# A change to a kernel

A Trainium2 kernel in Tile. Each change is traced through the code before it is run; then its result is given, and at the end why.

## The inputs

From the reference program:

~~~python
D_MODEL = 2048
BATCH = 1
SEQ = 512
DEPTH = 1
CHUNK = 64
PLE_DIM = 256
EPS = 1e-6
ATT_HEAD_DIM = 64
ATT_WIDTH = D_MODEL // 2
ATT_HEADS = ATT_WIDTH // ATT_HEAD_DIM
BAND_CHUNKS = 9
MAX_REL_DIST = 256
GLA_HEADS = 4
GLA_WIDTH = D_MODEL // 2
GLA_DV = GLA_WIDTH // GLA_HEADS
GLA_KEY_WIDTH = GLA_WIDTH // 2
GLA_DK = GLA_KEY_WIDTH // GLA_HEADS
GLA_GATE_RANK = 16
GLA_GATE_TAU = 16.0
MIX_WIDTH = ATT_WIDTH + GLA_WIDTH
IN_SPLITS = (ATT_WIDTH, ATT_WIDTH, ATT_WIDTH,
             GLA_KEY_WIDTH, GLA_KEY_WIDTH,
             GLA_WIDTH, GLA_WIDTH,
             GLA_GATE_RANK)
IN_PROJ_WIDTH = sum(IN_SPLITS)
D_FF = 5632
CONV_WIDTH = 3
kernel_name = "hybrid_chunked_attn_gla_convffn_ple"
_drawn_inputs = setup_inputs
def setup_inputs(seed: int = 0) -> dict:
    key = jax.random.key(seed)
    ks = jax.random.split(key, 20)
    f32 = jnp.float32
    def nrm(k, shape, scale):
        return jax.random.normal(k, shape, f32) * scale
    def gain(k, shape):
        return 1.0 + 0.05 * jax.random.normal(k, shape, f32)
    return {
        "x": nrm(ks[0], (BATCH, SEQ, D_MODEL), 1.0),
        "p": nrm(ks[1], (DEPTH, BATCH, SEQ, PLE_DIM), 1.0),
        "norm_mix_w": gain(ks[2], (DEPTH, D_MODEL)),
        "w_in": nrm(ks[3], (DEPTH, D_MODEL, IN_PROJ_WIDTH), D_MODEL ** -0.5),
        "att_rel_bias": nrm(ks[4], (DEPTH, ATT_HEADS, 2 * MAX_REL_DIST + 1), 0.3),
        "w_gla_gate_up": nrm(ks[5], (DEPTH, GLA_GATE_RANK, GLA_KEY_WIDTH), GLA_GATE_RANK ** -0.5),
        "b_gla_gate": nrm(ks[6], (DEPTH, GLA_KEY_WIDTH), 0.5),
        "gla_norm_w": gain(ks[7], (DEPTH, GLA_DV)),
        "w_out": nrm(ks[8], (DEPTH, MIX_WIDTH, D_MODEL), MIX_WIDTH ** -0.5),
        "norm_ffn_w": gain(ks[9], (DEPTH, D_MODEL)),
        "w_ffn_up": nrm(ks[10], (DEPTH, D_MODEL, 2 * D_FF), D_MODEL ** -0.5),
        "w_ffn_conv": nrm(ks[11], (DEPTH, CONV_WIDTH, 2 * D_FF), CONV_WIDTH ** -0.5),
        "b_ffn_conv": nrm(ks[12], (DEPTH, 2 * D_FF), 0.02),
        "w_ffn_down": nrm(ks[13], (DEPTH, D_FF, D_MODEL), D_FF ** -0.5),
        "norm_ple_w": gain(ks[14], (DEPTH, D_MODEL)),
        "w_ple_gate": nrm(ks[15], (DEPTH, D_MODEL, D_MODEL), D_MODEL ** -0.5),
        "w_ple_proj": nrm(ks[16], (DEPTH, PLE_DIM, D_MODEL), PLE_DIM ** -0.5),
        "final_norm_w": gain(ks[17], (D_MODEL,)),
    }
def setup_inputs(seed=0):
    import zlib
    import numpy as np
    out = dict(_drawn_inputs(seed))
    spreads = {}
    factors = {'gla_norm_w': 2.707, 'b_ffn_conv': 4.21, 'norm_ple_w': 21.289, 'att_rel_bias': 3.219}
    for name, (base, spread) in spreads.items():
        noise = np.random.default_rng([zlib.crc32(name.encode()), seed]).standard_normal(out[name].shape)
        drawn = base * np.exp(spread * noise) if base else spread * noise
        out[name] = __import__('jax').numpy.asarray(drawn.astype(out[name].dtype))
    for name, factor in factors.items():
        out[name] = (out[name] * factor).astype(out[name].dtype)
    return out
~~~

## The kernel

This version passes the check below. Parts that the changes do not touch are left out, as marked.

~~~python
from contextlib import ExitStack
import concourse.bass as bass
import concourse.tile as tile
from concourse import mybir
from concourse.masks import make_identity
from concourse._compat import with_exitstack
F32 = mybir.dt.float32
F32R = mybir.dt.float32r
I32 = mybir.dt.int32
AF = mybir.ActivationFunctionType
ALU = mybir.AluOpType
P = 128
T = 512
D = 2048
KD = D // P
CHUNK = 64
NCH = T // CHUNK
TT = T // P
EPS = 1e-6
DFF = 5632
FB = DFF // P
CHUNKS = (16, 14, 14)
TAU = 16.0
NEG = -1.0e30
OPS = ("R11", "R21", "R22", "N1", "T3", "N2", "T4")
PRODUCTS = {"P1": ("L11", "R11", "A"), "P2": ("L12", "R21", "B"), "P6": ("S2", "N2", "A"), "P5": ("S1", "N1", "C"),
            "P7": ("S3", "T3", "A"), "P3": ("S4", "R22", "C"), "P4": ("L22", "T4", "A"),
            "PP": ("L11", None, None)}
PLAIN = ("P1", "P2", "P6", "P5", "P7", "P3", "P4")
HALVES = ("P1", "P2", "P6", "P7", "P4", "P5", "P3")
RINGS = {"wr": ("r0", "r1", "r2"), "wh": ("h0", "h1", "h2"), "wl": ("l0", "l1", "l2")}
FRONT_RINGS = {"u": ("u0", "u1"), "c": ("c0",), "x": ("r6",)}
BACK_RINGS = {"u": ("u2", "u3", "u0", "u1"), "c": ("c1", "c2", "c0"), "x": ("x0", "x1")}
PAIR_TAGS = ("r3", "r4", "r5", "r6", "r7", "u0", "u1", "c0")
LATE = ("c1", "x0", "x1", "u2", "u3", "c2", "r8")
@with_exitstack
def encoder_block(ctx: ExitStack, tc: tile.TileContext, A, out):
    nc = tc.nc
    PSUM = bass.MemoryType.PSUM
    cp = ctx.enter_context(tc.tile_pool(name="const", bufs=1))
    tp = ctx.enter_context(tc.tile_pool(name="tmp", bufs=1))
    pg = ctx.enter_context(tc.tile_pool(name="pages", bufs=1))
    dp = ctx.enter_context(tc.tile_pool(name="dram", bufs=1, space=bass.MemoryType.DRAM))
    hctx = ExitStack()
    hp = hctx.enter_context(tc.tile_pool(name="h", bufs=1))
    pctx = ExitStack()
    pm = pctx.enter_context(tc.tile_pool(name="pm", bufs=4, space=PSUM))
    pa = pctx.enter_context(tc.tile_pool(name="pa", bufs=4, space=PSUM))
    class InOrder:
        def __init__(self, engine):
            self.engine, self.on = engine, False
        def __getattr__(self, name):
            f = getattr(self.engine, name)
            def call(*args, **kw):
                ins = f(*args, **kw)
                if self.on:
                    tc.keep_in_program_order(ins)
                return ins
            return call
    vec, act, ten = InOrder(nc.vector), InOrder(nc.scalar), InOrder(nc.tensor)
    ident = cp.tile([P, P], F32, name="ident")
    make_identity(nc, ident)
    ones = cp.tile([P, P], F32, name="ones")
    nc.gpsimd.memset(ones, 1.0)
    epst = cp.tile([P, 1], F32, name="epst")
    nc.gpsimd.memset(epst, EPS)
    warm = cp.tile([P, 1], F32, name="warm")
    pw = pa.tile([P, T], F32, tag="aux", name="pw")
    for _ in range(11):
        nc.tensor.matmul(pw[:, :P], ones, ones, start=True, stop=True)
    acc = cp.tile([P, T], F32, name="acc")
    rb = cp.tile([P, T], F32, name="rb")
    rtok = cp.tile([P, TT], F32, name="rtok")
    cw = cp.tile([P, 2 * FB, 4], F32, name="cw")
    counts = {}
    rings = dict(RINGS)
    def use_rings(new):
        rings.update(new)
        for ring in new:
            counts[ring] = 0
    def page(ring, name, dt=F32, shape=(P, 1024)):
        tags = rings[ring]
        i = counts.get(ring, 0)
        counts[ring] = i + 1
        tag = tags[i % len(tags)]
        return page_pool(tag).tile(list(shape), dt, tag=tag, name=name)
    late = []
    def page_pool(tag):
        return late[0] if tag in LATE else pg
    aux = [lambda name: pa.tile([P, T], F32, tag="aux", name=name)]
    def psum_mm(name):
        return pm.tile([P, T], F32, tag="mm", name=name)
    def psum_aux(name):
        return aux[0](name)
# ... lines 95 to 98 left out
        hi, lo = page("wh", name + "_h", F32R), page("wl", name + "_l", F32R)
# ... lines 100 to 110 left out
    def mm3(po, whi, wlo, act, start, stop):
        nc.tensor.matmul(po, whi, act[:, 0, :], start=start, stop=False)
        nc.tensor.matmul(po, whi, act[:, 1, :], start=False, stop=False)
        nc.tensor.matmul(po, wlo, act[:, 0, :], start=False, stop=stop)
    def proj(po, srcs, acts, name, order=None):
        nk = len(acts)
        order = list(order or range(nk))
        per = 8
        tiles = {}
        for i, kt in enumerate(order):
            h = kt // per
            if h not in tiles:
                tiles[h] = srcs[h] if isinstance(srcs[h], tuple) else wtile(srcs[h], f"{name}_{h}")
            hi, lo = tiles[h]
            o = (kt % per) * P
            mm3(po, hi[:, o:o + P], lo[:, o:o + P], acts[kt], i == 0, i == nk - 1)
    def split(dst, src):
        nc.scalar.activation(dst[:, 0, :], src, AF.Copy)
        nc.vector.tensor_tensor(dst[:, 1, :], src, dst[:, 0, :].bitcast(F32), ALU.subtract)
    def split_scaled(dst, src, col):
        nc.scalar.activation(dst[:, 0, :], src, AF.Copy, scale=col)
        nc.vector.scalar_tensor_tensor(dst[:, 1, :], src, col, dst[:, 0, :].bitcast(F32), ALU.mult, ALU.subtract)
    def sq_acc(src, first, cl=slice(0, T)):
        if first:
            act.activation(acc[:, cl], src, AF.Square)
        else:
            s = tp.tile([P, T], F32, tag="sq", name="sq")[:, cl]
            act.activation(s, src, AF.Square)
            vec.tensor_tensor(acc[:, cl], acc[:, cl], s, ALU.add)
    def rstd_tok(parts, n, dst):
# ... lines 141 to 146 left out
        w = tp.tile([P, 4 * TT], F32, tag="tok", name="tok", bufs=2)
# ... lines 148 to 154 left out
    def rstd_bc(rt):
        nt = rt.shape[1]
        dg = tp.tile([P, T], F32, tag="dg", name="dg")
        for t in range(nt):
            vec.tensor_scalar(dg[:, t * P:(t + 1) * P], ident, rt[:, t:t + 1], None, ALU.mult)
        pb = psum_aux("pb")[:, :nt * P]
        ten.matmul(pb, ones, dg[:, :nt * P], start=True, stop=True)
        return pb
    def rstd_wide(ones_r, parts, n, dst, a):
        c = parts[0].shape[1]
        ms = psum_aux("msw")[:, :c]
        for i, q in enumerate(parts):
            ten.matmul(ms, ones_r, q, start=i == 0, stop=i == len(parts) - 1)
        act.activation(dst, ms, AF.Ln, scale=1.0 / n, bias=epst)
        t = tp.tile([P, T], F32, tag="dg", name="nwt")[:, :c]
        vec.tensor_scalar(a, ms, 1.0 / n, EPS, ALU.mult, ALU.add)
        act.activation(dst, dst, AF.Exp, scale=-0.5)
        vec.tensor_tensor(t, dst, dst, ALU.mult)
        vec.scalar_tensor_tensor(t, t, -0.5, a, ALU.mult, ALU.mult)
        vec.scalar_tensor_tensor(dst, t, 1.5, dst, ALU.add, ALU.mult)
    def slot(i, name, dt=F32R):
        return hp.tile([P, 2, T], dt, tag=f"h{i}", name=name)
    pairs = [pg.tile([P, 2, T], F32, tag=t, name=f"pair_{t}") for t in PAIR_TAGS]
    def xslot(i, name):
        return pairs[i % 8][:, i // 8, :]
    cols = cp.tile([P, 4 * KD + 6], F32, name="cols")
# ... lines 181 to 183 left out
    h1 = []
    first = xslot(0, "x0_0")
    nc.scalar.dma_start(first, A["x"][0])
    nc.scalar.dma_start(cols, A["cols"])
    nc.scalar.activation(warm, ones[:, 0:1], AF.Copy)
    def load_input(kt):
        xt = xslot(kt, f"x0_{kt}") if kt else first
        if kt:
            nc.sync.dma_start(xt, A["x"][kt])
        h = slot(kt, f"h1_{kt}")
        split_scaled(h, xt, nmix[:, kt:kt + 1])
        h1.append(h)
        return xt
    def vproj(src, c, evict, first=False, between=None, then=None):
        ps = [psum_mm(f"v{c}_{t}") for t in range(TT)]
        for kp in range(KD // 2):
            xs = []
            if first and kp > 0:
                xs.append(load_input(2 * kp))
            hi, lo = wtile(src[c, kp], f"wv{c}_{kp}", 2 if first and kp < 2 else 1,
                           (lambda: xs.append(load_input(0))) if first and kp == 0 else None)
            if first:
                xs.append(load_input(2 * kp + 1))
                sq_acc(xs[0], kp == 0)
# ... lines 208 to 225 left out
    def first_stats():
        rstd_tok([acc], D, rtok)
        nc.scalar.activation(rb, rstd_bc(rtok), AF.Copy)
    xa, xb = [], []
    def scratch(name, shape):
        return dp.tile(list(shape), F32, name=name)
    def operand_scratch(name, kb):
        n = (min(4, kb), kb - 4)
        return {(op, g): dp.tile([P, n[g] * 256], F32, name=f"{name}_{op}{g}") for op in OPS for g in range(2)}
    def store_operand(xd, op, k, src):
        c = k % 4 * 256
        nc.sync.dma_start(xd[op, k // 4][:, c:c + 256], src)
# ... lines 238 to 241 left out
        def store(*names):
            for op in names if xd else ():
                store_operand(xd, op, k, ops[op])
# ... lines 245 to 254 left out
    X_TAGS = [(op, g) for op in ("R11", "R21", "N2", "N1", "T3", "R22", "T4") for g in range(2)]
    def xtile(op, g, name, dt=F32R):
        pool = xa[0] if X_TAGS.index((op, g)) < 6 else xb[0]
        return pool.tile([P, 2, 1024], dt, tag=f"{op}{g}", name=name)
# ... lines 259 to 262 left out
    def aux_bank(name):
        nbank[0] += 1
        return pp_.tile([P, T], F32, tag=aux_tags[nbank[0] % len(aux_tags)], name=name)
    class Stage:
        def __init__(self, name, units, kb, xd, weights, after, sums, edge, last=PLAIN, begin=None, begin_at=0,
# ... lines 268 to 279 left out
            if single:
                self.groups = [[u] for u in self.units]
                return
            self.units[0].first = True
            for i in range(2):
                self.units[i].head = i
                self.units[n - 2 + i].last = i
            self.groups = [self.units[:2]] + [[u] for u in self.units[2:-2]] + [self.units[-2:]]
        def load(self, op, g):
            w = self.n[g] * 256
            t = xtile(op, g, f"{self.name}_{op}{g}")
            self.x[op, g] = t
            nc.sync.dma_start(t[:, 1, :w].bitcast(F32), self.xd[op, g][:, :w])
        def split(self, op, g, body=True, tails=(0, 1)):
            w = self.n[g] * 256
            t = self.x[op, g]
            raw = t[:, 1, :w]
            if body:
                act.activation(t[:, 0, :w], raw.bitcast(F32), AF.Copy)
                vec.tensor_tensor(raw, raw.bitcast(F32), t[:, 0, :w].bitcast(F32), ALU.subtract)
            if self.chained and g == 1:
                for i in tails:
                    c, src = slice(512 + 256 * i, 768 + 256 * i), self.tail[i][op]
                    act.activation(t[:, 0, c], src, AF.Copy)
                    vec.tensor_tensor(t[:, 1, c], src, t[:, 0, c].bitcast(F32), ALU.subtract)
    NEEDS = {"dma": ("L11", "L12", "S1", "S2*", "S3", "L22"), "dve": ("L11", "L12", "L21", "L22", "S1*", "S2*"),
             "memory": ("L11", "L12", "S2", "S1", "S3", "S4", "L22"),
             "s3": ("L11", "L12", "L21", "L22", "S1*", "S2*")}
    class Unit:
        def __init__(self, stage, u, order, sums):
            self.stage, self.u, self.order, self.sums = stage, u, order, sums
            self.first, self.head, self.last = False, None, None
            self.w, self.tag = {}, {}
            if sums == "memory":
# ... lines 314 to 328 left out
    def raw_page(unit, name):
        unit.tag[name] = free.pop(0)
        t = page_pool(unit.tag[name]).tile([P, 1024], F32, tag=unit.tag[name], name=name.lower())
        unit.w[name] = t
        return t
    def made_page(unit, name):
        wanted.remove((unit, name + "*"))
        return raw_page(unit, name)
# ... lines 337 to 358 left out
    def sum_begin(unit, name):
        q = {"S1": "L21", "S3": "L21", "S2": "L11", "S4": "L12"}[name]
        sumd[unit, name] = scratch(f"{unit.stage.name}{unit.u}_{name}", (P, 1152))[:, :unit.stage.kb * P]
        tc.keep_in_program_order(nc.sync.dma_start(sumd[unit, name], unit.stage.weights(unit.u, q)))
    def sum_add(unit, name):
        q = {"S1": "L22", "S3": "L11", "S2": "S1", "S4": "S2"}[name]
        tc.keep_in_program_order(nc.gpsimd.dma_start(
            sumd[unit, name], sumd[unit, q] if q[0] == "S" else unit.stage.weights(unit.u, q), accum_op=ALU.add))
    def sum_chores(units):
        todo = [(u, name) for u in units for name in ("S1", "S3", "S2", "S4")]
        def chore(i):
            if i < len(todo):
                sum_begin(*todo[i])
            if 2 <= i < len(todo) + 2:
                sum_add(*todo[i - 2])
        return [lambda i=i: chore(i) for i in range(len(todo) + 2)]
    def used(unit, name):
        unit.uses[name] -= 1
        if unit.uses[name] == 0:
            free.append(unit.tag[name])
            issue()
# ... lines 380 to 406 left out
    def prep(i, own=None):
        prep_low(prep_high(i, own))
# ... lines 409 to 428 left out
        hi, lo = own or (page("wh", "wh", F32R), page("wl", "wl", F32R))
# ... lines 430 to 432 left out
    def prep_low(p):
        if p:
            unit, key, hi, lo, raw = p
            vec.tensor_tensor(lo, raw, hi.bitcast(F32), ALU.subtract)
            used(unit, key)
    banks = [f"b{i}" for i in range(3)]
    def bank(name):
        tag = banks.pop(0)
        return tag, pp_.tile([P, T], F32, tag=tag, name=name)
    def product(unit, prod, at=None, between=None):
# ... lines 443 to 449 left out
        hi, lo = unit.w[prod]
# ... lines 451 to 460 left out
    def collect(unit, prod):
        if prod == "PP":
            return
        b = PRODUCTS[prod][2]
        tag, t = unit.banks[b]
        t = t[:, 0:256]
        unit.left[b] -= 1
        if unit.left[b] == 0:
            banks.append(tag)
        if unit.o is None:
            unit.o = page("u", "u").rearrange("p (s t) -> p s t", s=2)
        quarter, sign = {"P1": ("C11", 1), "P2": ("C11", 1), "P6": ("C12", 1), "P5": ("C22", -1),
                         "P7": ("C22", -1), "P3": ("C12", 1), "P4": ("C21", -1)}[prod]
        s, h = int(quarter[1]) - 1, int(quarter[2]) - 1
        dst = unit.o[:, s, 256 * h:256 * h + 256]
        if quarter not in unit.have:
            unit.have.add(quarter)
            act.activation(dst, t, AF.Copy, scale=float(sign))
        else:
            vec.tensor_tensor(dst, dst, t, ALU.add if sign > 0 else ALU.subtract)
        unit.parts[quarter] -= 1
        if unit.last is not None and unit.stage.quarter and unit.parts[quarter] == 0:
            unit.stage.quarter(unit, quarter)
# ... lines 484 to 488 left out
    def load_x(src, unit):
        unit.xs = page("c", "xs").rearrange("p (s t) -> p s t", s=2)
        nc.sync.dma_start(unit.xs, src[unit.u])
    def residual(dst, unit):
        vec.tensor_tensor(unit.xs, unit.o, unit.xs, ALU.add)
        nc.sync.dma_start(dst[unit.u], unit.xs)
    def squares(unit, at, c=slice(0, T)):
        def square(s):
            if unit.first and s == 0:
                act.activation(acc[:, c], unit.xs[:, s, c], AF.Square)
            else:
                sqt[unit, s] = tp.tile([P, T], F32, tag="sq", name="sq")[:, c]
                act.activation(sqt[unit, s], unit.xs[:, s, c], AF.Square)
        def add(s):
            if (unit, s) in sqt:
                vec.tensor_tensor(acc[:, c], acc[:, c], sqt[unit, s], ALU.add)
        return [(at + i, k, lambda f=f, s=s: f(s)) for i, k, f, s in ((0, 2, square, 0), (1, 1, add, 0), (1, 2, square, 1),
                                                                      (2, 1, add, 1))]
    sqt = {}
    def weighted(col, unit):
        m = unit.u
        for s in range(2):
            act.activation(unit.o[:, s, :], unit.xs[:, s, :], AF.Copy, scale=col[:, m + 8 * s:m + 8 * s + 1])
# ... lines 512 to 520 left out
            def add():
                vec.tensor_tensor(unit.xs[:, s, c], unit.o[:, s, c], unit.xs[:, s, c], ALU.add)
            def scale():
                act.activation(unit.o[:, s, c], unit.xs[:, s, c], AF.Copy, scale=col[:, m + 8 * s:m + 8 * s + 1])
            def parts():
                if name == "C12":
                    vec.tensor_tensor(t["N1"], a0, a1, ALU.subtract)
                    vec.scalar_tensor_tensor(t["N2"], t["N1"], -1.0, b1, ALU.mult, ALU.subtract)
                    vec.tensor_tensor(t["T3"], b1, a1, ALU.subtract)
                if name == "C21":
                    vec.scalar_tensor_tensor(t["T4"], t["N2"], -1.0, b0, ALU.mult, ALU.subtract)
# ... lines 532 to 534 left out
    def after_norm(dst, xd, col):
        def after(unit):
            if unit.last is not None:
                return [(1, 0, lambda: nc.sync.dma_start(dst[unit.u], unit.xs))] + squares(unit, 6 + unit.last * 2)
            return [(0, 1, lambda: residual(dst, unit)), (1, 2, lambda: weighted(col, unit)),
                    (2, 1, lambda: store_pair(xd, unit.u, unit.o[:, 0, :], unit.o[:, 1, :]))] + squares(unit, 3)
        return after
    def after_add(dst):
        return lambda unit: [({0: 2, 1: 8}.get(unit.head, 0), 1, lambda: residual(dst, unit))]
    rb2 = rb[:, None, :].broadcast_to([P, 2, T])
    held = {}
    def after_up(unit):
        f = unit.u
        def scale():
            vec.tensor_tensor(unit.o, unit.o, rb2, ALU.mult)
            unit.c = page("c", "cv").rearrange("p (s t) -> p s t", s=2)
        def tap(s, j):
            blk = s * FB + f
            u, c = unit.o[:, s, :], unit.c[:, s, :]
            if j == 2:
                act.activation(c, u, AF.Identity, scale=cw[:, blk, 2:3], bias=cw[:, blk, 3:4])
            else:
                d = 2 - j
                vec.scalar_tensor_tensor(c[:, d:], u[:, :T - d], cw[:, blk, j:j + 1], c[:, d:], ALU.mult, ALU.add)
        def gate():
            g = unit.c[:, 1, :]
            vec.tensor_tensor(g, unit.c[:, 0, :], g, ALU.mult)
        def join():
            ci, k, second = unit.slot
            if second:
                store_pair(gd[ci], k, held[0], unit.c[:, 1, :])
            else:
                held[0] = unit.c[:, 1, :]
# ... lines 568 to 570 left out
    def load_gate(unit):
        load_x(streams[3], unit)
        unit.pp = page("x", "ppl").rearrange("p (s t) -> p s t", s=2)
        nc.sync.dma_start(unit.pp, ppd[unit.u].rearrange("s p t -> p s t"))
    def weigh_block(u, xs, s):
        act.activation(xs[:, s, :], xs[:, s, :], AF.Copy, scale=nfin[:, u + 8 * s:u + 8 * s + 1])
    def after_gate(unit):
        o, xs = unit.o, unit.xs
        return [(0, 1, lambda: vec.tensor_tensor(o, o, rb2, ALU.mult)),
                (0, 2, lambda: act.activation(o, o, AF.Sigmoid)),
                (1, 1, lambda: vec.tensor_tensor(o, o, unit.pp, ALU.mult)),
                (2, 1, lambda: vec.tensor_tensor(xs, xs, o, ALU.add)),
                (3, 3, lambda: weigh_block(unit.u, xs, 0)), (4, 2, lambda: weigh_block(unit.u, xs, 1)),
                (5, 0, lambda: nc.sync.dma_start(x3d[unit.u], xs))] + squares(unit, 2)
# ... lines 585 to 587 left out
    order, f0, slots = [], 0, {}
# ... lines 589 to 599 left out
        u.slot = slots[u.u]
    h1d = operand_scratch("h1", 8)
    vad, ond = scratch("vad", (8, P, TT, P)), scratch("ond", (4, P, 2, T))
    ps_, early = [], []
    def product3(po, hi, lo, x, first, last):
        ten.matmul(po, hi, x[:, 0, :], start=first, stop=False)
        ten.matmul(po, hi, x[:, 1, :], start=False, stop=False)
        ten.matmul(po, lo, x[:, 0, :], start=False, stop=last)
    def embedding(unit):
        hi, lo = unit.w["PP"]
        for i in range(4):
            if i % 2 == 0:
                o = (early[0].tile([P, 1024], F32, tag="pp_o", name="pp_o", bufs=4) if unit.u < 2 else
                     pg.tile([P, 1024], F32, tag="u1", name="pp_o") if (unit.u, i) == (3, 0) else page("c", "pp_o"))
# ... lines 614 to 622 left out
    TILES = ((3,), (2,), (1, 0))
    att = []
    ypair = []
    def attend(unit):
        b, M = unit.u, {}
        o = unit.o
        def tile_(name, cols, dt=F32, tag=None, bufs=1):
            return att[0].tile([P, cols], dt, tag=tag or name, name=name, bufs=bufs)
        def load_e():
            for s in range(2):
                nc.sync.dma_start(bias[:, s, :], A["bias"][2 * b + s])
        def mask():
            vec.memset(bias[0:64, :, T - CHUNK:T], NEG)
        def load_v():
            M["V"] = tile_("va", T).rearrange("p (k v) -> p k v", k=TT)
            nc.sync.dma_start(M["V"], vad[b])
        def high():
            for n in ("Q", "Kh", "Kl"):
                for s in range(2):
                    M[n, s] = tile_(f"{n}{s}", T, F32R)
            for s in range(2):
                a = slice(s * 64, s * 64 + 64)
                act.activation(M["Q", s][a], o[a, 0, :], AF.Copy, scale=0.125)
                for r in (a, slice(64 - s * 64, 128 - s * 64)):
                    act.activation(M["Kh", s][r], o[a, 1, :], AF.Copy)
        def low():
            for s in range(2):
                a, z = slice(s * 64, s * 64 + 64), slice(64 - s * 64, 128 - s * 64)
                vec.scalar_tensor_tensor(M["Q", s][z], o[a, 0, :], 0.125, M["Q", s][a].bitcast(F32), ALU.mult, ALU.subtract)
                for r in (a, z):
                    vec.tensor_tensor(M["Kl", s][r], o[a, 1, :], M["Kh", s][a].bitcast(F32), ALU.subtract)
        def scores(h):
            for s in range(2):
                psc = M["psc", s, h] = psum_aux("psc")
                for i, qt in enumerate(TILES[h]):
                    w = slice(256 * i, 256 * i + max(P * (qt + 1), 256))
                    nn = w.stop - w.start
                    ql = M["Q", s][:, qt * P:(qt + 1) * P]
                    ten.matmul(psc[:, w], ql, M["Kh", s][:, :nn], start=True, stop=False)
                    ten.matmul(psc[:, w], ql, M["Kl", s][:, :nn], start=False, stop=True)
        def soft(h):
            t, at = (tile_("scb", 768) if h == 1 else tile_("sc", 1024)), 0
            for s in range(2):
                for i, qt in enumerate(TILES[h]):
                    n = P * (qt + 1)
                    sc = M["sc", s, qt] = t[:, at:at + n]
                    mx = M["mx", s, qt] = tile_("mx", 4, bufs=8)
                    at += n
                    vec.tensor_tensor_reduce(sc, M["psc", s, h][:, 256 * i:256 * i + n], bias[:, s, T - n:T], 1.0, -3.0e38,
                                             ALU.add, ALU.max, mx[:, 0:1])
                    vec.tensor_scalar(mx[:, 1:2], mx[:, 0:1], -1.0, None, ALU.mult)
                    act.activation(sc, sc, AF.Exp, bias=mx[:, 1:2], accum_out=mx[:, 2:3])
        def normal(h):
            for s in range(2):
                for qt in TILES[h]:
                    sc, mx = M["sc", s, qt], M["mx", s, qt]
                    vec.reciprocal(mx[:, 3:4], mx[:, 2:3])
                    vec.tensor_scalar(sc, sc, mx[:, 3:4], None, ALU.mult)
        def turn(h):
            for s in range(2):
                ptr = M["ptr", s] = psum_aux("ptr")
                for i, qt in enumerate(TILES[h]):
                    for kt in range(qt + 1):
                        ten.transpose(ptr[:, (2 * i + kt) * P:(2 * i + kt + 1) * P], M["sc", s, qt][:, kt * P:(kt + 1) * P], ident)
        def evict(h):
            n = 3 * P if h else T
            if h < 2:
                M["PTt"] = tile_("PT", 3 * T)
            pt = M["PT", h] = M["PTt"][:, 768 * (h == 2):][:, :2 * n].rearrange("p (s t) -> p s t", s=2)
            for s in range(2):
                act.activation(pt[:, s], M["ptr", s][:, :n], AF.Copy)
        def values(h):
            if h == 0:
                M["y"] = pp_.tile([P, T], F32, tag="b3", name="py")
            for i, qt in enumerate(TILES[h]):
                for kt in range(qt + 1):
                    for s in range(2):
                        o = (2 * i + kt) * P
                        ten.matmul(M["y"][s * 64:(s + 1) * 64, qt * P:(qt + 1) * P], M["V"][:, kt, s * 64:(s + 1) * 64],
                                   M["PT", h][:, s, o:o + P], start=kt == 0, stop=kt == qt)
        def result():
            if b % 2 == 0:
                ypair[:] = [page("c", "yp").rearrange("p (s t) -> p s t", s=2)]
            act.activation(ypair[0][:, b % 2, :], M["y"], AF.Copy)
# ... lines 707 to 714 left out
    def after_gates(unit):
        g, M = unit.u - 8, {}
        def load():
            M["on"] = page("x" if g == 0 else "c", "on").rearrange("p (s t) -> p s t", s=2)
            nc.sync.dma_start(M["on"], ond[g])
        def times():
            vec.tensor_tensor(unit.o, unit.o, M["on"], ALU.mult)
        def pair():
            ops = store_pair(mixd if g < 2 else None, 4 + g, unit.o[:, 0, :], unit.o[:, 1, :])
            if g >= 2:
                tails[g - 2] = ops
        return [(0, 0, load), (0, 1, lambda: act.activation(unit.o, unit.o, AF.Silu)), (0, 2, times), (0, 3, pair)]
    def front_weights(u, q):
        j = {"1": u, "2": 8 + u}[q[1]] if u < 8 else 24 + 2 * (u - 8) + (q[1] == "2")
        return A["w_blk"][j, int(q[2]) - 1]
# ... lines 730 to 788 left out
        at, k = ((8, 1), (8, 1), (9, 1), (12, 1), (11, 3), (12, 3), (13, 3))[n]
        agenda[i0 + at].append((k, lambda op=op: wo.split(op, 1, False, (1,))))
    def embedding_load(raw):
        nc.sync.dma_start(raw.rearrange("p (k t) -> p k t", k=2), A["p"].rearrange("k p t -> p k t"))
        return raw
    def embedding_split(raw, t):
        ps_[:] = [t.rearrange("p h (k t) -> p k h t", k=2)]
        act.activation(t[:, 0, :], raw, AF.Copy)
        vec.tensor_tensor(t[:, 1, :], raw, t[:, 0, :].bitcast(F32), ALU.subtract)
    raws = {}
    agenda[i0 + 2].append((0, lambda: raws.update(p=embedding_load(pg.tile([P, 1024], F32, tag="u0", name="pT")))))
    agenda[i0 + 5].append((1, lambda: embedding_split(raws["p"], xtile("N1", 1, "ps"))))
    def attention_done():
        actx.close()
        late.append(ctx.enter_context(tc.tile_pool(name="late", bufs=1, side="right", reuse_waits="tile")))
        use_rings(BACK_RINGS)
        banks.append("b3")
        free.extend(("r6", "r7", "r8"))
        issue()
        nc.sync.dma_start(cw, A["conv"])
    def more_banks():
        aux_tags[:] = ["b6", "b7"]
        banks.extend(("b4", "b5"))
# ... lines 812 to 825 left out
    EARLY = {-10: (-3, "R21", 1), -7: (-2, "N2", 0), -6: (-1, "N2", 1)}
# ... lines 827 to 829 left out
    def reload(i):
        t = xtile(("R11", "R21")[i // 2], i % 2, "x3", F32)
        for j in range(2):
            m = 2 * i + j
            if m < 6:
                x3[m] = t[:, j, :].rearrange("p (s t) -> p s t", s=2)
                nc.sync.dma_start(x3[m], x3d[m])
    sq_page = {}
    both = slice(0, 2)
    def spare(name):
        tag = free.pop(0)
        return page_pool(tag).tile([P, 1024], F32, tag=tag, name=name)
    def times_norm(unit, s, c):
        o = unit.o[:, s, c]
        r = rb[:, None, c].broadcast_to([P, 2, 256]) if isinstance(s, slice) else rb[:, c]
        vec.tensor_tensor(o, o, r, ALU.mult)
        act.activation(o, o, AF.Sigmoid)
    def add_gated(unit, s, c):
        o, xs = unit.o[:, s, c], unit.xs[:, s, c]
        vec.tensor_tensor(o, o, unit.pp[:, s, c], ALU.mult)
        vec.tensor_tensor(xs, xs, o, ALU.add)
        if unit not in sq_page:
            sq_page[unit] = spare("q").rearrange("p (s t) -> p s t", s=2)
        act.activation(sq_page[unit][:, s, c], xs, AF.Square)
# ... lines 854 to 857 left out
    def gate_times(u):
        o, xs = u.o[:, 0, lo_half], u.xs[:, 0, lo_half]
        vec.tensor_tensor(o, o, u.pp[:, 0, lo_half], ALU.mult)
        vec.tensor_tensor(xs, xs, o, ALU.add)
    def square_first(u):
        sq_page[u] = spare("q").rearrange("p (s t) -> p s t", s=2)
        act.activation(sq_page[u][:, 0, lo_half], u.xs[:, 0, lo_half], AF.Square)
    def add_square(u, s, c):
        vec.tensor_tensor(acc[:, c], acc[:, c], sq_page[u][:, s, c], ALU.add)
    for n in range(2):
        u = stages[-1].units[n - 2]
        at = end + 4 + n
# ... lines 870 to 873 left out
    def mean_square(c):
        n = (c.stop - c.start) // P
        ms = psum_aux("ms")
        for t in range(n):
            ten.matmul(ms[:, t:t + 1], acc[:, c.start + t * P:c.start + t * P + P], ones[:, 0:1], start=True, stop=True)
        return ms[:, :n]
    def rstd_begin(ms):
        n = ms.shape[1]
        w = tp.tile([P, 4 * TT], F32, tag="tok", name="tok", bufs=2)
        vec.tensor_scalar(w[:, 0:n], ms, 1.0 / D, EPS, ALU.mult, ALU.add)
        act.activation(w[:, n:2 * n], w[:, 0:n], AF.Sqrt)
        return w[:, :4 * n]
    def rstd_end(w):
        n = w.shape[1] // 4
        a, y, t, r = (w[:, n * q:n * q + n] for q in range(4))
        vec.reciprocal(y, y)
        vec.tensor_tensor(t, y, y, ALU.mult)
        vec.scalar_tensor_tensor(t, t, -0.5, a, ALU.mult, ALU.mult)
        vec.scalar_tensor_tensor(r, t, 1.5, y, ALU.add, ALU.mult)
        return r
    norm = {}
    def norm_step(i):
        if i == 11:
            norm["ms"] = mean_square(slice(0, T))
        elif i == 12:
            norm["dg"] = tp.tile([P, T], F32, tag="dg", name="dg")
# ... lines 900 to 907 left out
    def norm_root():
        norm["w"] = rstd_begin(norm["ms"])
    vstage = {}
    def values_a(c, between=None, then=None):
        def place(t):
            vstage[c, t] = xslot(4 * c + t, "va")
            return vstage[c, t]
        vproj(A["w_v_a"], c, place, between=between, then=then)
        for t in range(TT):
            (nc.scalar if c else nc.sync).dma_start(vad[4 * c:4 * c + 4, :, t].rearrange("b p v -> p b v"),
                              vstage[c, t].rearrange("p (b v) -> p b v", b=4))
    shim = ctx.enter_context(tc.tile_pool(name="shim", bufs=1, side="right")).tile([P, 240], F32, tag="shim", name="shim")
    nc.gpsimd.memset(shim, 0.0)
    with ExitStack() as mix:
        vp = mix.enter_context(tc.tile_pool(name="v", bufs=1, side="right"))
        with ExitStack() as gctx:
            gp = gctx.enter_context(tc.tile_pool(name="gla", bufs=1, side="right"))
            reset = gp.tile([P, T], F32, name="reset")
            nc.gpsimd.memset(reset, 1.0)
            nc.gpsimd.memset(reset.rearrange("p (c j) -> p c j", j=CHUNK)[:, :, 0:1], 0.0)
            causal = gp.tile([P, P], I32, name="causal")
# ... lines 929 to 931 left out
            for i in range(2):
                t = gp.tile([P, T], F32, name=f"attnT{i}")
                nc.gpsimd.memset(t, 0.0)
                attn_t.append(t)
            V = vp.tile([P, TT, 1024], F32, tag="V", name="Vg")
            def input_pair(k):
                for i in (k, k + 8):
                    x = xslot(i, "")
                    vec.scalar_tensor_tensor(x, x, nmix[:, i:i + 1], rb, ALU.mult, ALU.mult)
                store_pair(h1d, k, xslot(k, ""), xslot(k + 8, ""), gp.tile([P, 1024], F32, tag="tp", name="tp", bufs=2))
# ... lines 942 to 947 left out
            up2 = gp.tile([P, T], F32R, name="up2")
# ... lines 949 to 963 left out
            lr = gp.tile([P, T], F32R, name="lr")
            lf = gp.tile([P, T], F32, tag="lf", name="lrf")[0:32]
# ... lines 966 to 970 left out
            ones_r = gp.tile([P, P], F32R, name="ones_r")
            nc.scalar.activation(ones_r, ones, AF.Copy)
            def gt(name, tag, bufs=1, cols=T):
                return gp.tile([P, cols], F32, tag=tag, name=name, bufs=bufs)
# ... lines 975 to 1020 left out
            def gla_core(hd, eb, en, dd, dec2):
# ... lines 1022 to 1045 left out
                S = [None] * TT
# ... lines 1047 to 1057 left out
                for vb in range(2):
# ... lines 1059 to 1069 left out
                    else:
                        s3 = tp.tile([P, T], F32, tag="sq", name="s3")
                        nc.scalar.activation(s3, ov, AF.Square)
                        nc.vector.tensor_tensor(s2, s2, s3, ALU.add)
                    o.append(ov)
                rg = gt("rg", "rg")
                sh, sl = (gp.tile([P, T], F32R, tag=n, name=n) for n in ("s2h", "s2l"))
                nc.scalar.activation(sh, s2, AF.Copy)
                nc.vector.tensor_tensor(sl, s2, sh.bitcast(F32), ALU.subtract)
                rstd_wide(ones_r, (sh, sl), 256, rg, gt("nwa", "nwa"))
                for vb in range(2):
                    nc.vector.scalar_tensor_tensor(o[vb], o[vb], gnw[:, vb:vb + 1], rg, ALU.mult, ALU.mult)
                    nc.sync.dma_start(ond[hd][:, vb], o[vb])
            chores.extend(sum_chores(summed[:4]))
            st = gla_proj(0)
            for hd in range(1, 4):
                nxt = gla_proj(hd)
                gla_core(hd - 1, *st)
                st = nxt
            values_a(0)
            gla_core(3, *st)
    xa.append(ctx.enter_context(tc.tile_pool(name="xa", bufs=1, side="right", reuse_waits="tile")))
    X0 = [(op, g) for op in ("R11", "R21", "N2") for g in range(2)]
    for op, g in X0:
        front.load(op, g)
    ectx = ExitStack()
    early.append(ectx.enter_context(tc.tile_pool(name="early", bufs=1, side="right", reuse_waits="tile")))
    raws["p"] = embedding_load(early[0].tile([P, 1024], F32, tag="pT", name="pT"))
    def operand_step(kp):
        if kp > 1:
            front.split(*X0[kp - 2])
        if kp == 3:
            embedding_split(raws["p"], early[0].tile([P, 2, 1024], F32R, tag="ps", name="ps"))
            issue()
    def operands_left():
        hctx.close()
        xb.append(ctx.enter_context(tc.tile_pool(name="xb", bufs=1, reuse_waits="tile")))
        pad = xb[0].tile([P, 8], F32, tag="pad", name="pad")
        nc.gpsimd.memset(pad, 0.0)
        for op in ("N1", "T3", "R22", "T4"):
            for g in range(2):
                front.load(op, g)
        free.extend(("r0", "r1", "r2"))
        issue()
        prep(0)
        prep(1)
        for g in range(2):
            front.split("N1", g)
    values_a(1, operand_step, operands_left)
    pctx.close()
    pp_ = ctx.enter_context(tc.tile_pool(name="banks", bufs=1, space=PSUM, reuse_waits="tile"))
    for t in range(4):
        pp_.tile([P, T], F32, tag=f"b{t}", name="unused")
    aux[0] = aux_bank
    actx = ExitStack()
    def open_attention():
        ectx.close()
        att.append(actx.enter_context(tc.tile_pool(name="att", bufs=1, side="right", reuse_waits="tile")))
    agenda[2].append((0, open_attention))
    use_rings(FRONT_RINGS)
    bias = pg.tile([P, 2, T], F32, tag="r7", name="bias")
    for e in (vec, act, ten):
        e.on = True
    for i, (unit, prod) in enumerate(steps[:-4]):
        st = unit.stage
        now[0] = i
        todo = sorted(agenda[i], key=lambda x: x[0])
        for k, f in todo:
            if k == 0:
                f()
        behind = i == base[front.units[2]]
        if not behind:
            coming = prep_high(i + 2) if i < len(steps) - 5 else None
        for k, f in todo:
            if k == 1:
                f()
        if behind:
            coming = prep_high(i + 2)
        prep_low(coming)
        product(unit, prod)
        for k, f in todo:
            if k > 1:
                f()
        if st.chained and st is not wo:
            norm_step(i - base[st.units[0]])
        if i == len(steps) - 5:
            add_gated(units[-2], 1, lo_half)
        if i - len(steps) in EARLY:
            p, op, g = EARLY[i - len(steps)]
            t = xtile(op, g, "last")
            prep(len(steps) + p, (t[:, 0, :], t[:, 1, :]))
        collect(unit, prod)
        if st.chained and st is not wo and unit.head is not None and i == base[unit] + 11:
            norm_root()
        if st is stages[-1] and unit.last is not None:
            if prod == "P4" and unit is units[-2]:
                times_norm(unit, 1, lo_half)
        elif prod == unit.order[-1]:
            begin = i + 1
            if st.pace:
                begin = max(begin, base[st.units[0]] + int(st.pace[0] + st.pace[1] * unit.pos))
            if unit.pos - len(st.units) in st.late:
                begin += st.late[unit.pos - len(st.units)]
            for at, k, f in st.after(unit):
                agenda[begin + at].append((k, f))
    def sums_by_token(parts, ms=None, done=True):
        first = ms is None
        if first:
            ms = psum_aux("ms")[:, :2]
        for n, q in enumerate(parts):
            for t in range(2):
                ten.matmul(ms[:, t:t + 1], q[:, t * P:t * P + P], ones[:, 0:1], start=first and n == t == 0,
                           stop=done and n == len(parts) - 1, skip_group_check=True)
        return ms
    def root_begin(ms):
        w = tp.tile([P, 4 * TT], F32, tag="tok", name="tok", bufs=2)
        a, y, t, r = (w[:, 2 * q:2 * q + 2] for q in range(4))
        act.activation(y, ms, AF.Sqrt, scale=1.0 / D, bias=epst)
        vec.tensor_scalar(a, ms, 1.0 / D, EPS, ALU.mult, ALU.add)
        return a, y, t, r
    def root_end(c, a, y, t, r):
        vec.reciprocal(y, y)
        vec.tensor_tensor(t, y, y, ALU.mult)
        vec.scalar_tensor_tensor(t, t, -0.5, a, ALU.mult, ALU.mult)
        vec.scalar_tensor_tensor(r, t, 1.5, y, ALU.add, ALU.mult)
        dg = tp.tile([P, T], F32, tag="dg", name="dg")[:, c]
        for i in range(2):
            vec.tensor_scalar(dg[:, i * P:(i + 1) * P], ident, r[:, i:i + 1], None, ALU.mult)
        return dg
    def spread(dg):
        pb = bank("pb")[1][:, 0:256]
        ten.matmul(pb, ones, dg, start=True, stop=True)
        return pb
    def finish(c, r, ms):
        for m in ms:
            t = x3[m][:, :, c]
            vec.tensor_tensor(t, t, r[:, None, :].broadcast_to([P, 2, 256]), ALU.mult)
            nc.sync.dma_start(out2[m][:, :, c], t)
    u6, u7 = units[-2:]
    x3[6], x3[7] = u6.xs, u7.xs
    def weigh_part(unit, ss, c):
        for s in ss:
            m = unit.u + 8 * s
            act.activation(unit.xs[:, s, c], unit.xs[:, s, c], AF.Copy, scale=nfin[:, m:m + 1])
    def turn(n):
        t = bank("turned")[1]
        for b in range(4):
            m, s = 2 * (n % 2) + b // 2, b % 2
            c = slice(256 + n // 2 * P, 384 + n // 2 * P)
            ten.transpose(t[:, b * P:b * P + P], x3[m][:, s, c], ident)
        return t
    def turned_out(n, t, r):
        if n % 2 == 0:
            turned_page[:] = [spare("turned")]
        o = turned_page[0][:, n % 2 * T:n % 2 * T + T]
        act.activation(o, t, AF.Copy, scale=r[:, n // 2:n // 2 + 1])
        m = 2 * (n % 2)
        nc.sync.dma_start(out2[m + n // 2][:, :, hi_half], o.rearrange("p (s t) -> p s t", s=2))
    turned_page = []
    def turn_first(m):
        t = psum_aux("turned")
        for b in range(4):
            ten.transpose(t[:, b * P:b * P + P], x3[m][:, b % 2, b // 2 * P:b // 2 * P + P], ident)
        return t
    def turned_first_out(m, t, r):
        o = spare("turned")[:, :T]
        for i in range(2):
            c = slice(256 * i, 256 * i + 256)
            act.activation(o[:, c], t[:, c], AF.Copy, scale=r[:, i:i + 1])
        nc.sync.dma_start(out2[m][:, :, lo_half], o.rearrange("p (s t) -> p s t", s=2))
    lo, hi = lo_half, hi_half
    sq = lambda u, s, c: sq_page[u][:, s, c]
    ms, rs = {}, {}
    product(u6, "P5")
    times_norm(u7, 1, lo)
    for u in (u6, u7):
        add_square(u, 0, lo)
    add_square(u6, 1, lo)
    add_gated(u7, 1, lo)
    collect(u6, "P5")
    product(u7, "P5")
    times_norm(u6, 1, hi)
    add_square(u7, 1, lo)
    act.activation(warm, ones[:, 0:1], AF.Sqrt)
    add_gated(u6, 1, hi)
    collect(u7, "P5")
    product(u6, "P3", 8, lambda: ms.update(lo=sums_by_token([acc[:, lo]])))
    w0 = root_begin(ms["lo"])
    d0 = root_end(lo, *w0)
    times_norm(u7, 1, hi)
    weigh_part(u6, range(2), lo)
    add_gated(u7, 1, hi)
    collect(u6, "P3")
    product(u7, "P3", 8, lambda: rs.update(lo=spread(d0)))
    times_norm(u6, 0, hi)
    weigh_part(u7, range(2), lo)
    finish(lo, rs["lo"], (0,))
    add_gated(u6, 0, hi)
    weigh_part(u7, (1,), hi)
    weigh_part(u6, (1, 0), hi)
    finish(lo, rs["lo"], (1,))
    collect(u7, "P3")
    m1 = sums_by_token([acc[:, hi], sq(u6, 1, hi), sq(u7, 1, hi)], done=False)
    turned = [turn(n) for n in range(2)]
    m1 = sums_by_token([sq(u6, 0, hi)], m1, done=False)
    turned += [turn(n) for n in range(2, 4)]
    first = turn_first(4)
    times_norm(u7, 0, hi)
    act.activation(warm, ones[:, 0:1], AF.Sqrt)
    finish(lo, rs["lo"], (2,))
    add_gated(u7, 0, hi)
    m1 = sums_by_token([sq(u7, 0, hi)], m1)
    finish(lo, rs["lo"], (3, 6))
    turned_first_out(4, first, w0[3])
    w1 = root_begin(m1)
    d1 = root_end(hi, *w1)
    rs["hi"] = spread(d1)
    finish(lo, rs["lo"], (7,))
    turned_out(0, turned[0], w1[3])
    finish(hi, rs["hi"], (4,))
    turned_out(1, turned[1], w1[3])
    weigh_part(u7, (0,), hi)
    finish(hi, rs["hi"], (5,))
    turned_out(2, turned[2], w1[3])
    finish(hi, rs["hi"], (6,))
    turned_out(3, turned[3], w1[3])
    finish(hi, rs["hi"], (7,))
    finish(lo, rs["lo"], (5,))
def _blocks(w):
    import numpy as np
    k, m = w.shape
    return np.ascontiguousarray(w.reshape(k // 1024, 8, P, m // P, P).transpose(3, 0, 2, 1, 4).reshape(m // P, k // 1024, P, 1024))
def _vblocks(w):
    import numpy as np
    return np.ascontiguousarray(w.reshape(KD // 2, 2, P, 2, T).transpose(3, 0, 2, 1, 4).reshape(2, KD // 2, P, 1024))
def _layout(x, p, norm_mix_w, w_in, att_rel_bias, w_gla_gate_up, b_gla_gate, gla_norm_w,
            w_out, norm_ffn_w, w_ffn_up, w_ffn_conv, b_ffn_conv, w_ffn_down,
            norm_ple_w, w_ple_gate, w_ple_proj, final_norm_w):
    import numpy as np
    c = np.ascontiguousarray
    cols = lambda v: c(v.reshape(-1, P).T)
    wi = w_in[0]
    a = {
        "x": c(x[0].T).reshape(KD, P, T),
        "p": c(p[0, 0].T).reshape(2, P, T),
        "cols": c(np.concatenate([cols(v) for v in (norm_mix_w[0], norm_ffn_w[0], norm_ple_w[0], final_norm_w,
                                                    b_gla_gate[0], gla_norm_w[0])], axis=1)),
        "gate_up": np.concatenate([w_gla_gate_up[0], w_gla_gate_up[0]], axis=0),
        "w_blk": _blocks(np.concatenate([wi[:, 0:2048], wi[:, 3072:4096], wi[:, 5120:6144]], axis=1)),
        "w_v_a": _vblocks(wi[:, 2048:3072]),
        "w_v_g": _vblocks(wi[:, 4096:5120]),
        "w_gate": c(wi[:, 6144:6160].reshape(KD, P, 16).transpose(1, 0, 2).reshape(P, KD * 16)),
        "w_out": _blocks(w_out[0].reshape(8, 2, P, D).transpose(1, 0, 2, 3).reshape(D, D)),
        "w_up": _blocks(w_ffn_up[0]),
        "conv": c(np.concatenate([w_ffn_conv[0], b_ffn_conv[0][None]], axis=0).reshape(4, 2 * FB, P).transpose(2, 1, 0)),
        "w_ple_gate": _blocks(w_ple_gate[0]),
        "w_ple_proj": c(w_ple_proj[0].reshape(2, P, 4, 4, P).transpose(2, 1, 3, 0, 4).reshape(4, P, 1024)),
    }
    f0 = 0
    for ci, n in enumerate(CHUNKS):
        wd = w_ffn_down[0][f0 * P:(f0 + n) * P]
        a[f"w_dn{ci}"] = c(wd.reshape(2, n // 2, P, KD, P).transpose(3, 0, 2, 1, 4).reshape(KD, 2, P, n // 2 * P))
        f0 += n
    pos = np.arange(P)[:, None] + (T - P) - np.arange(T)[None, :]
    a["bias"] = c(att_rel_bias[0][:, np.clip(pos, -256, 256) + 256])
    return a
def kernel(**inputs):
    import numpy as np
    import concourse.bacc as bacc
    from concourse.bass_utils import run_bass_kernel_spmd
    arrays = _layout(**{k: np.asarray(v) for k, v in inputs.items()})
    nc = bacc.Bacc("TRN2", target_bir_lowering=False, num_devices=1, dynamic_dma_scratch_size=4096)
    A = {}
    for n, a in arrays.items():
        A[n] = nc.dram_tensor("in_" + n, a.shape, mybir.dt.from_np(a.dtype), kind="ExternalInput").ap()
    out = nc.dram_tensor("out_0", (KD, P, T), F32, kind="ExternalOutput").ap()
    with tile.TileContext(nc) as tc:
        encoder_block(tc, A, out)
    r = run_bass_kernel_spmd(nc, [{"in_" + n: a for n, a in arrays.items()}], core_ids=[0])
    y = r.results[0]["out_0"]
    y = y.copy()
    f = y[[4, 12], :, :256].copy()
    for t in range(2):
        for b in range(2):
            y[4 + 8 * b, :, t * P:t * P + P] = f[t].reshape(P, 2, P)[:, b].T
    h = y[:, :, 256:].copy()
    for n in range(4):
        for j in range(2):
            m, t = 2 * (n % 2) + j, n // 2
            place = h[2 * (n % 2) + t + 8 * j].reshape(P, 2, P)
            for b in range(2):
                y[m + 8 * b, :, 256 + t * P:384 + t * P] = place[:, b].T
    return np.ascontiguousarray(y.reshape(D, T).T).reshape(1, T, D)
~~~

## The check

Each version is built for the chip and then run in the instruction-level simulator with its race detector on. The run must end, and the outputs must be finite and agree with the reference within bounds. A version can fail by a data race, a semaphore race, a deadlock, NaN or inf, wrong values, a read of memory that it has not written, or a refusal by the build. The simulator fills memory that was never written with NaN and refuses most reads of bytes that still belong to an earlier tile. Tile gives a tile its slot at its first write; tiles of one tag take their slots in the order in which the code first writes them, while other ready work may be reordered; a deadlock over slots is found when the kernel is built.

## Change 1, to the kernel above

~~~diff
--- before.py
+++ after.py
@@ -1267,21 +1267,21 @@
     add_gated(u6, 0, hi)
     weigh_part(u7, (1,), hi)
     weigh_part(u6, (1, 0), hi)
-    finish(lo, rs["lo"], (1,))
     collect(u7, "P3")
     m1 = sums_by_token([acc[:, hi], sq(u6, 1, hi), sq(u7, 1, hi)], done=False)
     turned = [turn(n) for n in range(2)]
     m1 = sums_by_token([sq(u6, 0, hi)], m1, done=False)
     turned += [turn(n) for n in range(2, 4)]
-    first = turn_first(4)
+    first = turn_first(4), turn_first(5)
     times_norm(u7, 0, hi)
     act.activation(warm, ones[:, 0:1], AF.Sqrt)
-    finish(lo, rs["lo"], (2,))
+    finish(lo, rs["lo"], (1,))
     add_gated(u7, 0, hi)
     m1 = sums_by_token([sq(u7, 0, hi)], m1)
-    finish(lo, rs["lo"], (3, 6))
-    turned_first_out(4, first, w0[3])
+    finish(lo, rs["lo"], (2, 3, 6))
+    turned_first_out(4, first[0], w0[3])
     w1 = root_begin(m1)
+    turned_first_out(5, first[1], w0[3])
     d1 = root_end(hi, *w1)
     rs["hi"] = spread(d1)
     finish(lo, rs["lo"], (7,))
@@ -1294,7 +1294,6 @@
     finish(hi, rs["hi"], (6,))
     turned_out(3, turned[3], w1[3])
     finish(hi, rs["hi"], (7,))
-    finish(lo, rs["lo"], (5,))
 def _blocks(w):
     import numpy as np
     k, m = w.shape
@@ -1348,10 +1347,11 @@
     r = run_bass_kernel_spmd(nc, [{"in_" + n: a for n, a in arrays.items()}], core_ids=[0])
     y = r.results[0]["out_0"]
     y = y.copy()
-    f = y[[4, 12], :, :256].copy()
-    for t in range(2):
-        for b in range(2):
-            y[4 + 8 * b, :, t * P:t * P + P] = f[t].reshape(P, 2, P)[:, b].T
+    for m in (4, 5):
+        f = y[[m, m + 8], :, :256].copy()
+        for t in range(2):
+            for b in range(2):
+                y[m + 8 * b, :, t * P:t * P + P] = f[t].reshape(P, 2, P)[:, b].T
     h = y[:, :, 256:].copy()
     for n in range(4):
         for j in range(2):
~~~

### Trace

1. The hunks, in order.
   - Hunk 1a moves `finish(lo, rs["lo"], (1,))` from before `collect(u7, "P3")` to after the Sqrt warm-up. It touches x3[1], the lo spread bank and out2[1].
   - Hunk 1b changes `first = turn_first(4)` to `first = turn_first(4), turn_first(5)`. This adds one `psum_aux("turned")` tile and four transposes of x3[5][:, s, 0:256].
   - Hunk 1c folds `finish(lo, ..., (2,))` into `(2, 3, 6)`. `turned_first_out(4, ...)` now takes `first[0]`.
   - Hunk 1d adds `turned_first_out(5, first[1], w0[3])` after `root_begin(m1)`. This adds one `spare` page, two scalar copies and a DMA to out2[5], columns 0:256.
   - Hunk 2 drops the final `finish(lo, rs["lo"], (5,))`.
   - Hunk 3 makes the host untwist m = 4 and m = 5 instead of 4 only.

2. The moved `finish(lo, ..., (1,))`. It multiplies x3[1][:, :, 0:256] by `rs["lo"]` and stores it. Could the later transposes read x3[1] lo columns already scaled, or not yet scaled? `turn(n)` uses `c = slice(256 + n // 2 * P, 384 + n // 2 * P)`, so 256:384 or 384:512, which are disjoint from 0:256. The lo bank's tag is popped from `banks` and never appended again, so no later `bank()` call claims it. The move is closed by those column ranges. The same holds for (2,).

3. Host and output layout for m = 5. `turned_first_out` copies o[:, 0:256] from t[:, 0:256] with scale r[:, 0:1], and o[:, 256:512] with r[:, 1:2]. In `turn_first`, block b holds slab `b % 2`, token tile `b // 2`. So half i is token tile i, with slabs 0 and 1 side by side. The store rearranges `(s t)` with s=2 into out2[m], so slab position i carries token tile i. The host takes `f = y[[m, m + 8], :, :256]`, where f[t] is token tile t with P tokens as rows. It is reshaped (P, 2, P), and `[:, b].T` gives features by tokens for row m + 8b. Values agree for both 4 and 5, assuming out2[m] pairs rows m and m+8, the pairing the m = 4 decode already assumes. The rows the following `h` loop rewrites are m in 0..3 (and +8), columns 256 onward, so there is no overlap.

4. Removal of `finish(lo, ..., (5,))`. Is any lo part of row 5 left unwritten, or scaled twice? `finish(hi, rs["hi"], (5,))` writes only columns 256:512. The lo half is now written by `turned_first_out(5, ...)` alone. x3[5] lo is read by the transposes and not modified by any later printed line. Closed.

5. Operands of the added transposes. `ten.transpose(t[:, ...], x3[5][...], ident)` has fp32 in SBUF, fp32 out in PSUM and a 128-wide block, the form used for m = 4. x3[5] is loaded by `reload` (m < 6: `nc.sync.dma_start(x3[m], x3d[m])`), so its bytes have a writer. `w0[3]` is r of the lo root, written by `root_end(lo, *w0)` earlier. The "tok" tag has bufs=2: w0's tile and m1's root tile are the two, provided no third "tok" tile follows, and none does in the printed tail. So the read of w0[3] after `root_begin(m1)` meets an unreclaimed slot.

6. The added page. `spare("turned")` pops `free`; the number of entries left at that moment depends on `issue` and `used` traffic with left-out lines, so the total cannot be formed. This stays unsettled and is not used.

7. The PSUM side of `turn_first(5)`. `psum_aux` calls `aux[0]`, which is `aux_bank`: `nbank[0] += 1` and `tag=aux_tags[nbank[0] % len(aux_tags)]`. `more_banks` sets `aux_tags[:] = ["b6", "b7"]`, so the tags alternate with period two, in a pool with bufs=1. Which aux tiles are live at this point?
   - `m1 = sums_by_token([acc[:, hi], ...], done=False)` has ms None, so it calls `psum_aux("ms")`. Call the counter N; the tag is b6 or b7, say X.
   - `turn(n)` for n = 0..3 uses `bank("turned")`, not aux, so the counter does not move.
   - `sums_by_token([sq(u6, 0, hi)], m1, done=False)` reuses m1; the counter does not move.
   - `turn_first(4)` takes N+1, the other tag Y.
   - `turn_first(5)` takes N+2, which modulo 2 is N, so tag X again, the tag of m1.

8. Might `aux_tags` hold three names by then, through a left-out line? The printed tail counts the banks. PSUM has 8 banks per partition, and each [P, 512] fp32 tile is one 2 KiB bank. `banks` starts as b0, b1, b2, then gains "b3" and ("b4", "b5"): six. The tail pops and never returns one for the lo spread, four for `turn`, and one for the hi spread: 1 + 4 + 1 = 6. The C tags of u6 and u7 are returned by `collect` before `turn` begins. All six are consumed, leaving exactly b6 and b7 for aux. The printed lines show no third aux tag, and the count leaves no bank for one.

9. Is m1 finished before `turn_first(5)` writes tag X? No. After it come `m1 = sums_by_token([sq(u7, 0, hi)], m1)`, whose two matmuls close the group with stop, and `root_begin(m1)`, whose Sqrt and `tensor_scalar` read it. Tile releases a slot only after all accessors of the tile, so m1's slot X is released only after those. The first transpose of `turn_first(5)` is the first write of the new X tile and needs that release.

10. Can the scheduler run the last m1 matmuls ahead of the transposes? `for e in (vec, act, ten): e.on = True` makes every `ten` call go through `tc.keep_in_program_order(ins)`. Both are `ten` calls: `ten.transpose` in `turn_first` and `ten.matmul` in `sums_by_token`. The transposes come first in code. So the transposes of m = 5 wait for the release of m1, the release waits for m1's last matmuls, and those are held in order behind the transposes on the same engine. That is a cycle.

11. Does the earlier version close the same question? There, only `turn_first(4)` on Y follows m1, and no aux tile after it, so no later tile claims X after m1. Y previously belonged to the lo `ms`, whose last reader `root_begin(ms["lo"])` comes well before. So the older order has no cycle; the second aux tile makes one.

12. Weighing. Steps 2 to 5 find data flow, columns and host decoding consistent. Step 6 is open but cannot come before the slot question. The certain fault is step 10: with two aux tags of one buffer each, the third aux tile of the tail claims the bank of the still-open sum m1, on every schedule, because TensorE order is pinned. No wrong value arises from the shared bank, since Tile would not hand out the slot before release. The forecast is a deadlock over slots, found when the kernel is built.

Verdict before the run: it deadlocks (chance of passing: 3 in 100).

### Result

The version deadlocked.

~~~text
DeadlockException: Deadlock detected!
Tile turned_26955 (needed by I-26956, InstMatmult from kernel.py::55) is waiting for a slot of tag 'b6' of pool 'banks' (bufs=1); all of that tag's slots are held by ms_26921.
If the tiles on a line above must be live at the same time, raise bufs= for their tag or give some of them another tag.
  line 1345, in kernel: with tile.TileContext(nc) as tc:
~~~

## Trying a fix

Steps 7 to 10 found this: ms_26921 is m1 on tag 'b6', and turned_26955 is the tile of `turn_first(5)`, whose first transpose is I-26956. A repair must issue those transposes after `root_begin(m1)`, the last reader of m1, since no bank is spare.

~~~diff
--- before.py
+++ after.py
@@ -1273,5 +1273,5 @@
     m1 = sums_by_token([sq(u6, 0, hi)], m1, done=False)
     turned += [turn(n) for n in range(2, 4)]
-    first = turn_first(4), turn_first(5)
+    first = turn_first(4)
     times_norm(u7, 0, hi)
     act.activation(warm, ones[:, 0:1], AF.Sqrt)
@@ -1280,7 +1280,7 @@
     m1 = sums_by_token([sq(u7, 0, hi)], m1)
     finish(lo, rs["lo"], (2, 3, 6))
-    turned_first_out(4, first[0], w0[3])
+    turned_first_out(4, first, w0[3])
     w1 = root_begin(m1)
-    turned_first_out(5, first[1], w0[3])
+    turned_first_out(5, turn_first(5), w0[3])
     d1 = root_end(hi, *w1)
     rs["hi"] = spread(d1)
~~~

The tile for m = 5 still takes 'b6', but m1's last matmul, Sqrt and `tensor_scalar` now precede its first transpose in each pinned order, so the release no longer waits on that transpose. `spread(d1)` follows without feeding back. Pages are popped in the same order as in the failing version. The remaining risk is a page slot or a value fault that the deadlock hid; the m = 4 path, identical in form, makes that small. Chance of passing: 92 in 100.

The patched version passed the check.

The run confirms that the rotation can return to m1's bank once the sum has been read, and that the page, stores and host decoding for m = 5 work; it was not run on a chip. The patch cures the fault and keeps the change whole, giving up only the early place of those transposes. "must issue" is too strong: the tile of `turn_first(4)`, reused after `turned_first_out(4, ...)`, would also be free.

## Why change 1 failed

The deciding rule is Tile's: a slot of a tag with bufs=1 frees only after all accessors of its tile, so a tile whose later accessors are pinned behind the newcomer's first write blocks that write. Before the change, `turn_first(4)` was the last aux tile of the tail, and it took the tag of the lo `ms`, already read by `root_begin(ms["lo"])`.

On a chip. The build stops while the instructions are being ordered, so no program exists and nothing reaches a chip.

The trace in hindsight. The deciding steps are 7 to 10. Two clauses of step 12 are false. It says that step 6 cannot come before the slot question, but an empty `free` would fail at `free.pop(0)` while the code runs, before the slots are ordered. It also calls the tile of `turn_first(5)` the third aux tile of the tail: it is the third counted from m1, and the fourth of the tail, since the lo `ms` comes first.

Step 6 rested on left-out lines (`issue`). The deadlock is raised at `with tile.TileContext(nc) as tc:`, after the lines of `encoder_block` have run, so `free.pop(0)` for that page found an entry. The patched version takes the same page and passes, so the page's slot is no obstacle either. It also ran the host decoding and store coverage for m = 5, which bears out steps 3 and 4. Step 8's doubt about a third aux tag is settled by the message.

To carry over. When a change adds a tile from a rotating set of single-buffer tags, count the allocations since each tile that is still live. If the rotation lands on one with any accessor that has to come after the new tile's first write, by a pinned engine order or by a dependency, its slot cannot free and the build deadlocks.
